# A change to a kernel

A Trainium2 kernel in Tile. Each change is traced through the code before it is run; then its result is given, and at the end why.

## The inputs

From the reference program:

~~~python
D_MODEL = 1024
BATCH = 1
SEQ = 1024
DEPTH = 1
N_MIXERS = 2
POOL_EXPAND = 2
D_POOL = POOL_EXPAND * D_MODEL
POOL_WINDOWS = (2, 4, 8, 16)
N_POOL_GROUPS = len(POOL_WINDOWS)
POOL_GROUP = D_POOL // N_POOL_GROUPS
HEAD_DIM = 64
N_HEADS = D_MODEL // HEAD_DIM
N_KV = 4
HPG = N_HEADS // N_KV
D_ATT = N_HEADS * HEAD_DIM
D_KV = N_KV * HEAD_DIM
N_BRANCH = 3
CMP_BLOCK = 32
CMP_STRIDE = 16
CMP_HIDDEN = 4 * HEAD_DIM
SEL_BLOCK = 64
SEL_TOPN = 8
WINDOW = 256
Q_BLOCK = 64
NSA_SPLITS = (D_ATT, D_KV, D_KV, D_KV, D_KV, D_KV, D_KV, D_ATT, N_BRANCH * N_HEADS)
NSA_VALUE_SLOTS = (2, 4, 6)
D_NSA_IN = sum(NSA_SPLITS)
N_POOL_LAYERS = (DEPTH + N_MIXERS - 1) // N_MIXERS
N_NSA_LAYERS = DEPTH // N_MIXERS
DN_ALPHA = (2.0 * DEPTH) ** 0.25
DN_BETA = (8.0 * DEPTH) ** -0.25
LN_EPS = 1e-5
NEG_INF = -1e30
FORCE_SCORE = 1e9
DEPTH_2 = 2
GRID_W = 64
CTX_LEN = 256
N_HEADS_2 = D_MODEL // HEAD_DIM
A_KV_HEADS = 4
A_GROUPS = N_HEADS_2 // A_KV_HEADS
A_WINDOW = 128
A_BLOCK = 128
def setup_inputs(seed=0):
    out = dict(first_inputs(seed))
    for name, value in second_inputs(seed + 1).items():
        if name != "x":
            out[name + "_2"] = value
    return out
def setup_inputs(seed=0):
    import zlib
    import numpy as np
    out = dict(_drawn_inputs(seed))
    spreads = {}
    factors = {'ln_b': 2.734,
     'pool_scale': 79.561,
     'b_ada_2': 8.0,
     'a_sink_2': 44.691,
     'b_rel_bias_2': 4.474,
     'ctx_2': 2.864}
    for name, (base, spread) in spreads.items():
        noise = np.random.default_rng([zlib.crc32(name.encode()), seed]).standard_normal(out[name].shape)
        drawn = base * np.exp(spread * noise) if base else spread * noise
        out[name] = __import__('jax').numpy.asarray(drawn.astype(out[name].dtype))
    for name, factor in factors.items():
        out[name] = (out[name] * factor).astype(out[name].dtype)
    return out
~~~

## The kernel

This version passes the check below. Parts that the changes do not touch are left out, as marked.

~~~python
import itertools
from contextlib import ExitStack
import numpy as np
import concourse.bass as bass
import concourse.tile as tile
from concourse import mybir
F32 = mybir.dt.float32
F32R = mybir.dt.float32r
AF = mybir.ActivationFunctionType
OP = mybir.AluOpType
PSUM = bass.MemoryType.PSUM
DRAM = bass.MemoryType.DRAM
P = 128
D = 1024
S = 1024
C = 256
KT = D // P
HD = 64
H = 16
KV = 4
WINDOWS = (2, 4, 8, 16)
EPS = 1e-5
ALPHA1 = 2.0 ** 0.25
ALPHA2 = 4.0 ** 0.25
NEG = -1e30
HALO = 16
BT_LEN = 489
SPILLED = 8
P_SLOTS = 21
CTX_RATE = 0.7
GROUPS = ((0, 3), (3, 6), (6, 8))
R_GA, R_BA, R_GATEA, R_SCA, R_SHCA, R_GATECA, R_GB, R_BB, R_GATEB, R_GCB, R_BCB = range(11)
def f32(ap):
    return ap.bitcast(F32)
def pump(gen, n):
    for _ in range(n):
        if next(gen, StopIteration) is StopIteration:
            return
def chain(*gens):
    for g in gens:
        yield from g
def mix(a, b, n):
    live = [a, b]
    while live:
        for g, k in ((a, n), (b, 1)):
            for _ in range(k):
                if g in live and next(g, StopIteration) is StopIteration:
                    live.remove(g)
        yield
def drive(main, fill, rate):
    due = 0.0
    for _ in main:
        due += rate
        while due >= 1.0:
            due -= 1.0
            if next(fill, StopIteration) is StopIteration:
                rate = due = 0.0
class Kernel:
    def __init__(self, ctx, tc, io, dbg=None):
        self.ctx, self.tc, self.nc, self.io = ctx, tc, tc.nc, io
        self.dbg = dbg or {}
    def pool(self, stack, name, bufs=1, space=None):
        kw = {} if space is None else {"space": space}
        return stack.enter_context(
            self.tc.tile_pool(name=name, bufs=bufs, reuse_waits="tile", **kw)
        )
    def mm(self, out, lhsT, rhs, start, stop):
        self.nc.tensor.matmul(out, lhsT, rhs, start=start, stop=stop)
    def split(self, hi, lo, src, lo_eng):
        self.nc.scalar.copy(hi, src)
        lo_eng.tensor_tensor(lo, src, f32(hi), op=OP.subtract)
    def load_w(self, src):
        nc = self.nc
        raw = self.wp.tile([P, 512], F32, name="w_raw", tag="wr")
        nc.sync.dma_start(raw, src)
        hi = self.wp.tile([P, 512], F32R, name="w_hi", tag="wh")
        lo = self.wp.tile([P, 512], F32R, name="w_lo", tag="wl")
        self.split(hi, lo, raw, next(self.lo_eng))
        return hi, lo
    def mm3(self, outs, wh, wl, first, last):
        for ps, xh, _ in outs:
            self.mm(ps, wh, xh, first, False)
        for ps, _, xl in outs:
            self.mm(ps, wh, xl, False, False)
        for ps, xh, _ in outs:
            self.mm(ps, wl, xh, False, last)
    def proj(self, w, outs, nk=KT):
        for half in range(nk // 4):
            hi, lo = self.load_w(w[:, half * 512:(half + 1) * 512])
            for k in range(4):
                kt = half * 4 + k
                sl = slice(k * P, (k + 1) * P)
                self.mm3([(ps, xh(kt), xl(kt)) for ps, xh, xl in outs],
                         hi[:, sl], lo[:, sl], kt == 0, kt == nk - 1)
                yield
    def u_slices(self, c0, c1):
        return (lambda kt: self.UH[:, kt, c0:c1]), (lambda kt: self.UL[:, kt, c0:c1])
    def proj_seq(self, w, psum_tile, done):
        ws = [self.load_w(w[:, h * 512:(h + 1) * 512]) for h in range(2)]
        for c in range(2):
            ps = psum_tile()
            xh, xl = self.u_slices(c * 512, (c + 1) * 512)
            for kt in range(KT):
                hi, lo = ws[kt // 4]
                sl = slice((kt % 4) * P, (kt % 4 + 1) * P)
                self.mm3([(ps, xh(kt), xl(kt))], hi[:, sl], lo[:, sl], kt == 0, kt == KT - 1)
                yield
            done(c, ps)
            yield
    def row(self, pool, src, name, **kw):
        t = pool.tile([P, D], F32, name=name, **kw)
        self.nc.sync.dma_start(t, src.partition_broadcast(P))
        return t
    def transpose_split(self, src, trp, hi_of, lo_of, tag="tr"):
        nc = self.nc
        for b in range(2):
            pt = trp.tile([P, 4, P], F32, name="tr", tag=tag)
            for j in range(4):
                k = 4 * b + j
                nc.tensor.transpose(pt[:, j, :], src[:, k * P:(k + 1) * P], self.ident)
            hi = hi_of(b)
            nc.scalar.copy(hi, pt)
            nc.vector.tensor_tensor(lo_of(b), pt, f32(hi), op=OP.subtract)
    def normalise(self, r, out):
        nc, sm = self.nc, self.small
        st = sm.tile([P, 2, 6], F32, name="bn_st", tag="bn_st")
        for b in range(2):
            nc.vector.bn_stats(st[:, b, :], r[:, b * 512:(b + 1) * 512])
        mv = sm.tile([P, 4], F32, name="bn_mv", tag="bn_mv")
        nc.vector.bn_aggr(mv[:, 0:2], st)
        nc.vector.tensor_scalar(mv[:, 2:3], mv[:, 1:2], EPS, None, op0=OP.add)
        nc.gpsimd.tensor_tensor(mv[:, 2:3], mv[:, 2:3], self.mhalf, op=OP.pow)
        nc.vector.scalar_tensor_tensor(mv[:, 3:4], mv[:, 0:1], -1.0, mv[:, 2:3], op0=OP.mult, op1=OP.mult)
        nc.scalar.activation(out, r, AF.Identity, bias=mv[:, 3:4], scale=mv[:, 2:3])
    def silu2(self, out, z):
        nc = self.nc
        nc.scalar.activation(out, z, AF.Tanh, scale=0.5)
        nc.vector.scalar_tensor_tensor(out, out, 1.0, z, op0=OP.add, op1=OP.mult)
    def setup(self):
        nc, io, ctx = self.nc, self.io, self.ctx
        cp = self.cp = self.pool(ctx, "const")
        self.small = self.pool(ctx, "small", 4)
        self.up = self.pool(ctx, "u")
        self.wp = self.pool(ctx, "w", 4)
        self.dram = self.pool(ctx, "scratch", space=DRAM)
        self.ident = cp.tile([P, P], F32, name="ident")
        nc.sync.dma_start(self.ident, io["ident"])
        self.mhalf = cp.tile([P, 1], F32, name="mhalf")
        nc.vector.memset(self.mhalf, -0.5)
        self.ones = cp.tile([P, 2], F32R, name="ones")
        nc.vector.memset(f32(self.ones), 1.0)
        self.negsink = cp.tile([P, H], F32, name="negsink")
        nc.sync.dma_start(self.negsink, io["sink"].partition_broadcast(P))
        nc.vector.tensor_scalar(self.negsink, self.negsink, -1.0, None, op0=OP.mult)
        self.hscale = cp.tile([P, 16], F32, name="hscale")
        nc.sync.dma_start(self.hscale, io["pool_scale"])
        nc.vector.tensor_scalar(self.hscale, self.hscale, 0.5, None, op0=OP.mult)
        self.cinv = cp.tile([P, 16], F32, name="cinv")
        nc.sync.dma_start(self.cinv, io["cinv"])
        cc = cp.tile([P, 16], F32, name="cc")
        nc.sync.dma_start(cc, io["cvec"])
        self.sc = cp.tile([P, 16], F32, name="sc")
        self.silu2(self.sc, cc)
        nc.vector.tensor_scalar(self.sc, self.sc, 0.5, None, op0=OP.mult)
        d = self.dram
        self.rows = d.tile([11, D], F32, name="rows")
        self.x1s = d.tile([S, D], F32, name="x1s")
        self.hs = d.tile([S, D], F32, name="hs")
        self.kca = d.tile([KV, P, 768], F32, name="kca")
        self.kcb = d.tile([H, P, 768], F32, name="kcb")
        self.gsp = d.tile([SPILLED, P, S], F32, name="gsp")
        self.osp = d.tile([2, KT, 2, P, S], F32, name="osp")
    def new_u(self):
        self.UH = self.up.tile([P, KT, S], F32R, name="UH", tag="UH")
        self.UL = self.up.tile([P, KT, S], F32R, name="UL", tag="UL")
    def ada(self, layer, sp, ax):
        nc, io = self.nc, self.io
        got = {}
        for part in range(3):
            who = (0, 1) if layer == 0 or part < 2 else (0,)
            acc = [sp.tile([P, D], F32, name=f"acc{w}", tag="s") for w in who]
            for kt in range(KT):
                raw = sp.tile([P, D], F32, name="ada_w", tag="s")
                nc.sync.dma_start(raw, io["w_ada"][layer, part, kt])
                for w in who:
                    col = self.sc[:, w * 8 + kt:w * 8 + kt + 1]
                    if kt == 0:
                        nc.vector.tensor_scalar(acc[w], raw, col, None, op0=OP.mult)
                    else:
                        nc.vector.scalar_tensor_tensor(acc[w], raw, col, acc[w], op0=OP.mult, op1=OP.add)
                yield
            brow = sp.tile([1, D], F32, name="brow", tag="s")
            nc.sync.dma_start(brow, io["b_ada"][layer, part:part + 1, :])
            for w in who:
                res = sp.tile([1, D], F32, name=f"ada{part}{w}", tag="s")
                for b in range(2):
                    hl = sp.tile([P, 2, 512], F32R, name="ada_hl", tag="s")
                    a = acc[w][:, b * 512:(b + 1) * 512]
                    self.split(hl[:, 0, :], hl[:, 1, :], a, nc.gpsimd)
                    ps = ax.tile([P, 512], F32, name="ada_ps", tag="ax")
                    self.mm(ps[0:2, :], self.ones, hl[:, 0, :], True, False)
                    self.mm(ps[0:2, :], self.ones, hl[:, 1, :], False, True)
                    nc.vector.scalar_tensor_tensor(
                        res[:, b * 512:(b + 1) * 512], ps[0:1, :], 1.0 if part == 1 else 0.0,
                        brow[:, b * 512:(b + 1) * 512], op0=OP.add, op1=OP.add)
                got[part, w] = res
                yield
            if part == 1:
                for w in who:
                    sh, s1 = got.pop((0, w)), got.pop((1, w))
                    if layer == 0 and w == 1:
                        nc.sync.dma_start(self.rows[R_SCA:R_SCA + 1], s1)
                        nc.sync.dma_start(self.rows[R_SHCA:R_SHCA + 1], sh)
                        continue
                    g = sp.tile([1, D], F32, name="ada_g", tag="s")
                    b_ = sp.tile([1, D], F32, name="ada_b", tag="s")
                    ln = 2 if layer == 0 else 0
                    nc.sync.dma_start(g, io["lng"][ln:ln + 1])
                    nc.sync.dma_start(b_, io["lnb"][ln:ln + 1])
                    nc.gpsimd.tensor_tensor(g, g, s1, op=OP.mult)
                    nc.gpsimd.tensor_tensor(b_, b_, s1, op=OP.mult)
                    nc.gpsimd.tensor_tensor(b_, b_, sh, op=OP.add)
                    rg, rb = {(0, 0): (R_GA, R_BA), (1, 0): (R_GB, R_BB), (1, 1): (R_GCB, R_BCB)}[layer, w]
                    nc.sync.dma_start(self.rows[rg:rg + 1], g)
                    nc.sync.dma_start(self.rows[rb:rb + 1], b_)
                yield
            if part == 2:
                for w in who:
                    r = {(0, 0): R_GATEA, (0, 1): R_GATECA, (1, 0): R_GATEB}[layer, w]
                    nc.sync.dma_start(self.rows[r:r + 1], got.pop((2, w)))
                yield
    def load_x(self):
        nc, io = self.nc, self.io
        for kt in range(KT):
            for b in range(2):
                raw = self.wp.tile([P, 512], F32, name="x_raw", tag="wr")
                sl = slice(b * 512, (b + 1) * 512)
                nc.sync.dma_start(raw, io["xT"][kt * P:(kt + 1) * P, sl])
                self.split(self.UH[:, kt, sl], self.UL[:, kt, sl], raw, nc.vector)
    def both(self, pj):
        ps = [pj.tile([P, 512], F32, name="pj", tag="pj") for _ in range(2)]
        outs = [(ps[c],) + self.u_slices(c * 512, (c + 1) * 512) for c in range(2)]
        return ps, outs
    def pool_u(self, g, ct, sp, pu, pj):
        nc = self.nc
        w = WINDOWS[g]
        ps, outs = self.both(pj)
        yield from self.proj(self.io["w_in"][g * 4 + ct], outs)
        N = HALO + S
        u = pu.tile([P, N], F32, name="pool_u", tag="pu")
# ... lines 251 to 254 left out
        bufs = [pu.tile([P, N], F32, name=f"pool_s{i}", tag="pu") for i in range(2)]
# ... lines 256 to 263 left out
        ed = self.small.tile([P, 16], F32, name="edge", tag="edge")
        nc.vector.tensor_tensor(ed[:, :e], cur[:, HALO:HALO + e], self.cinv[:, :e], op=OP.mult)
        nc.vector.tensor_tensor(m[:, :e], ed[:, :e], u[:, HALO:HALO + e], op=OP.subtract)
        mh = sp.tile([P, S], F32R, name="m_hi", tag="s")
        ml = sp.tile([P, S], F32R, name="m_lo", tag="s")
        self.split(mh, ml, m, nc.gpsimd)
        return mh, ml
    def pool_group(self, g, sp, pu, pj):
        nc, io = self.nc, self.io
        ms = []
        for ct in range(4):
            ms.append((yield from self.pool_u(g, ct, sp, pu, pj)))
        for ct in range(4):
            ps, outs = self.both(pj)
            yield from self.proj(io["w_in"][16 + g * 4 + ct], outs)
            z = pu.tile([P, HALO + S], F32, name="pool_z", tag="pu")
            for c in range(2):
                self.silu2(z[:, c * 512:(c + 1) * 512], ps[c])
            ps = [pj.tile([P, 512], F32, name="pj", tag="pj") for _ in range(2)]
            outs = [(ps[c], (lambda kt, c=c: ms[kt][0][:, c * 512:(c + 1) * 512]),
                     (lambda kt, c=c: ms[kt][1][:, c * 512:(c + 1) * 512])) for c in range(2)]
            yield from self.proj(io["w_grp"][g * 4 + ct], outs, nk=4)
            col = g * 4 + ct
            gt = sp.tile([P, S], F32, name=f"gT{col}", tag="s")
            for c in range(2):
                sl = slice(c * 512, (c + 1) * 512)
                nc.vector.scalar_tensor_tensor(gt[:, sl], ps[c], self.hscale[:, col:col + 1], z[:, sl],
                                               op0=OP.mult, op1=OP.mult)
            if col < SPILLED:
                nc.sync.dma_start(self.gsp[col], gt)
            self.gT.append(gt)
    def pool_out(self, ps, sp, pu):
        nc, io = self.nc, self.io
        rg, rb = (self.row(sp, io[n][2], f"row_{n}", tag="s") for n in ("lng", "lnb"))
        rga, rba = (self.row(sp, self.rows[i], f"row{i}", tag="s") for i in (R_GA, R_BA))
        self.new_u()
        for t0, t1 in GROUPS:
            n = t1 - t0
            acc = [ps.tile([P, D], F32, name="acc", tag="acc", bufs=3) for _ in range(n)]
            order = list(range(SPILLED, 16)) + list(range(SPILLED))
            for kt in order:
                gs = pu.tile([P, 2, 384], F32R, name="gs", tag="pu")
                if kt < SPILLED:
                    g = sp.tile([P, 512], F32, name="g_in", tag="h", bufs=8)[:, :n * P]
# ... lines 308 to 319 left out
            for t in range(n):
                tok = slice((t0 + t) * P, (t0 + t + 1) * P)
                x = sp.tile([P, D], F32, name="x_tok", tag="s")
# ... lines 323 to 325 left out
                x1 = sp.tile([P, D], F32, name="x1", tag="s")
# ... lines 327 to 329 left out
                nc.vector.tensor_tensor(x, x, rga, op=OP.mult)
                nc.vector.tensor_tensor(x, x, rba, op=OP.add)
                self.transpose_split(x, ps, lambda b: self.UH[:, 4 * b:4 * b + 4, tok],
                                     lambda b: self.UL[:, 4 * b:4 * b + 4, tok])
    def ctx_path(self, sp, cj, ax):
        nc, io = self.nc, self.io
        small = self.small
        half = lambda name: [sp.tile([P, 4, C], F32R, name=f"{name}{b}", tag="s") for b in range(2)]
        def turned(x, h, l, t):
            cols = slice(t * P, (t + 1) * P)
            self.transpose_split(x, ax, lambda b: h[b][:, :, cols], lambda b: l[b][:, :, cols], tag="ax")
        sc, sh = (self.row(sp, self.rows[i], f"ctx_row{i}", tag="s") for i in (R_SCA, R_SHCA))
        uh, ul = half("uch"), half("ucl")
        for t in range(2):
            x = sp.tile([P, D], F32, name="ctx_tok", tag="s")
# ... lines 345 to 349 left out
        def cproj(w):
            ps = cj.tile([P, 512], F32, name="cj", tag="cj")
            yield from self.proj(w, [(ps[:, :C], lambda kt: uh[kt // 4][:, kt % 4, :],
                                      lambda kt: ul[kt // 4][:, kt % 4, :])])
            return ps[:, :C]
        def keys_values(wk, wv, name):
            kc = [sp.tile([P, 768], F32R, name=f"{name}{j}", tag="s") for j in range(4)]
            for t in range(2):
                ps = yield from cproj(wk[t])
                for e in range(2):
                    self.dup_keys(kc[2 * t + e][:, 0:C], kc[2 * t + e][:, C:2 * C], ps, e)
            ws = [self.load_w(wv[:, h * 512:(h + 1) * 512]) for h in range(4)]
            for t in range(2):
                ps = cj.tile([P, 512], F32, name="cj", tag="cj")[:, :C]
                cols = slice(t * P, (t + 1) * P)
                yield from self.values(ws, lambda kt: (uh[kt // 4][:, kt % 4, cols], ul[kt // 4][:, kt % 4, cols]), ps)
                for j in range(4):
                    o = kc[j][:, 512 + t * P:512 + (t + 1) * P]
                    src = ps[:, j * HD:(j + 1) * HD]
                    self.split(o[:, 0:HD], o[:, HD:P], src, nc.vector)
            return kc
        kc = yield from keys_values(io["a_k"], io["a_v"], "kc")
        for j in range(KV):
            nc.sync.dma_start(self.kca[j], f32(kc[j]))
        oc = [sp.tile([P, 4, C], F32, name=f"oc{b}", tag="s") for b in range(2)]
        def qproj(hp):
            ps = yield from cproj(io["a_q"][hp])
            q = sp.tile([P, 2, C], F32R, name="qc", tag="h", bufs=8)
            for e in range(2):
                a, b = e * HD, (1 - e) * HD
                self.split(q[a:a + HD, e, :], q[b:b + HD, e, :], ps[a:a + HD, :], nc.vector)
            return q
        q = yield from qproj(0)
        for hp in range(KT):
# ... lines 384 to 386 left out
            for i in range(2):
                s = ax.tile([P, 2, C], F32, name="sc", tag="ax")
# ... lines 389 to 392 left out
                st = small.tile([P, 8], F32, name="cst", tag="cst")
# ... lines 394 to 397 left out
                p = sp.tile([P, 2, C], F32, name="pc", tag="h", bufs=8)
# ... lines 399 to 409 left out
            sg = sp.tile([P, C], F32, name="sgc", tag="h", bufs=8)
# ... lines 411 to 413 left out
            for i in range(2):
                p = units[i]
                pt = ax.tile([P, 2, 2, P], F32, name="ptc", tag="ax")
# ... lines 417 to 419 left out
                hl = sp.tile([P, 2, 2, 256], F32R, name="ptc_hl", tag="s")
                src = pt.rearrange("p k j q -> p k (j q)")
                self.split(hl[:, 0], hl[:, 1], src, nc.vector)
                o = ax.tile([P, 256], F32, name="oc_ps", tag="ax")
# ... lines 424 to 427 left out
                tmp = small.tile([HD, 256], F32, name="otmp", tag="otmp", bufs=2)
# ... lines 429 to 438 left out
        ys = [sp.tile([P, D], F32, name="ctx_y", tag="s") for _ in range(2)]
        for c in range(2):
            sl = slice(c * 512, (c + 1) * 512)
            acc = [ax.tile([P, 512], F32, name="acc_c", tag="ax") for _ in range(2)]
            for kt in range(KT):
                wh, wl = self.load_w(io["a_out"][kt, :, sl])
# ... lines 445 to 452 left out
        rg, rb = (self.row(sp, self.rows[i], f"ctx_row{i}", tag="s") for i in (R_GCB, R_BCB))
        uh, ul = half("ubh"), half("ubl")
        for t in range(2):
            x = sp.tile([P, D], F32, name="ctx_tok", tag="s")
# ... lines 457 to 463 left out
        for h in range(4):
            kc = yield from keys_values(io["b_k"][2 * h:2 * h + 2], io["b_v"][h], "kcb")
            for j in range(4):
                nc.sync.dma_start(self.kcb[h * 4 + j], f32(kc[j]))
    def dup_keys(self, hi, lo, src, e):
        nc = self.nc
        a, b = e * HD, (1 - e) * HD
        nc.scalar.copy(hi[a:a + HD, :], src[a:a + HD, :])
        nc.scalar.copy(hi[b:b + HD, :], src[a:a + HD, :])
        nc.vector.tensor_tensor(lo[a:a + HD, :], src[a:a + HD, :], f32(hi[a:a + HD, :]), op=OP.subtract)
        nc.vector.tensor_tensor(lo[b:b + HD, :], src[a:a + HD, :], f32(hi[a:a + HD, :]), op=OP.subtract)
    def values(self, ws, x_of, ps):
        for kt in range(KT):
            hi, lo = ws[kt // 2]
            sl = slice((kt % 2) * 256, (kt % 2 + 1) * 256)
            xh, xl = x_of(kt)
            self.mm(ps, xh, hi[:, sl], kt == 0, False)
            self.mm(ps, xh, lo[:, sl], False, False)
            self.mm(ps, xl, hi[:, sl], False, kt == KT - 1)
            if kt % 2:
                yield
    def rope(self, c, ps, out, rp):
        nc = self.nc
        sl = slice(c * 512, (c + 1) * 512)
        x = rp.tile([P, 512], F32, name="rp_x", tag="rp")
        nc.scalar.copy(x, ps)
        xs = rp.tile([P, 512], F32, name="rp_s", tag="rp")
        for qd in range(4):
            o = (qd ^ 1) * 32
            nc.sync.dma_start(xs[o:o + 32, :], x[qd * 32:(qd + 1) * 32, :])
        nc.vector.tensor_tensor(out, ps, self.cos[:, sl], op=OP.mult)
        nc.gpsimd.tensor_tensor(xs, xs, self.sin[:, sl], op=OP.mult)
        nc.gpsimd.tensor_tensor(out, out, xs, op=OP.add)
    def scores(self, q, blocks, kc, kh, kl, mask, ctx_first, init, st, j, ps, lp, scale):
        nc = self.nc
        b0, b1 = blocks
        W = (b1 - b0) * P
        n = W + C
        s = ps.tile([P, D], F32, name="s", tag="s", bufs=2)
# ... lines 503 to 512 left out
        sp = lp.tile([P, 642], F32, name="sp", tag="sp", bufs=self.sp_bufs)
# ... lines 514 to 525 left out
    def attend(self, weights, v_of, ps, lp):
        nc = self.nc
        (w0, o0), (w1, o1) = weights
        at = [{k: i for i, k in enumerate(o)} for o in (o0, o1)]
# ... lines 530 to 532 left out
        banks, cols = [[]], 0
# ... lines 534 to 541 left out
        for bank in banks:
            pt = ps.tile([P, 512], F32, name="pt", tag="pt", bufs=self.pt_bufs)
# ... lines 544 to 551 left out
            hl = lp.tile([P, 2, 512], F32R, name="pt_hl", tag="pth", bufs=self.pth_bufs)
# ... lines 553 to 555 left out
        o = ps.tile([P, 256], F32, name="o", tag="o", bufs=1)
        for i, (k, j0, j1, hl, c0) in enumerate(parts):
# ... lines 558 to 562 left out
        tmp = self.small.tile([HD, 256], F32, name="otmp", tag="otmp", bufs=2)
        nc.scalar.copy(tmp, o[HD:P, :])
        return o, tmp
    def a_unit(self, hp, i, qs, kh, kl, kc, vt, ot, ps, lp):
# ... lines 567 to 569 left out
        st = self.small.tile([P, 6], F32, name="ast", tag="ast")
# ... lines 571 to 581 left out
    def spill_o(self, layer, hp, ot, lp):
        nc = self.nc
        for c in range(2):
            sl = slice(c * 512, (c + 1) * 512)
            hi = lp.tile([P, 512], F32R, name="o_hi", tag="og", bufs=2)
            lo = lp.tile([P, 512], F32R, name="o_lo", tag="og", bufs=2)
            self.split(hi, lo, ot[:, sl], nc.gpsimd)
            nc.sync.dma_start(self.osp[layer, hp, 0][:, sl], f32(hi))
            nc.sync.dma_start(self.osp[layer, hp, 1][:, sl], f32(lo))
    def layer_a(self, ps, lp):
        nc, io = self.nc, self.io
        self.pt_bufs, self.pth_bufs, self.sp_bufs = 2, 3, 4
        self.cos = lp.tile([P, S], F32, name="cos", tag="cos")
        self.sin = lp.tile([P, S], F32, name="sin", tag="sin")
        self.maska = lp.tile([P, 640], F32, name="maska", tag="maska")
        self.mask7 = lp.tile([P, 512], F32, name="mask7", tag="mask7")
        for t in ("cos", "sin", "maska", "mask7"):
            nc.sync.dma_start(getattr(self, t), io[t])
        vt = lp.tile([P, 8, KV, P], F32R, name="vt", tag="vt")
        pj = lambda: ps.tile([P, 512], F32, name="pj", tag="pj", bufs=1)
        wide = lambda: ps.tile([P, D], F32, name="s", tag="s", bufs=2)[:, 0:512]
        kr, kcs, kk = {}, {}, {}
        def k_job(t, tile_of):
            r = lp.tile([P, S], F32, name="k_r", tag="kr", bufs=1)
            yield from self.proj_seq(io["a_k"][t], tile_of,
                                     lambda c, x: self.rope(c, x, r[:, c * 512:(c + 1) * 512], lp_rp))
            kr[t] = r
        def kv_job(j):
            kh = lp.tile([P, S], F32R, name="kh", tag="k", bufs=4)
            kl = lp.tile([P, S], F32R, name="kl", tag="k", bufs=4)
            kc = lp.tile([P, 768], F32R, name="kc", tag="kc", bufs=2)
            nc.sync.dma_start(f32(kc), self.kca[j])
            for c in range(2):
                sl = slice(c * 512, (c + 1) * 512)
                self.dup_keys(kh[:, sl], kl[:, sl], kr[j // 2][:, sl], j % 2)
                yield
            kk[j] = (kh, kl, kc)
        def q_job(hp, tile_of):
            q = [lp.tile([P, S], F32R, name=f"q{e}", tag="q", bufs=4) for e in range(2)]
            def done(c, x):
                r = lp.tile([P, 512], F32, name="q_r", tag="rp", bufs=3)
                self.rope(c, x, r, lp_rp)
                sl = slice(c * 512, (c + 1) * 512)
                for e in range(2):
                    a, b = e * HD, (1 - e) * HD
                    self.split(q[e][a:a + HD, sl], q[e][b:b + HD, sl], r[a:a + HD, :], nc.gpsimd)
            yield from self.proj_seq(io["a_q"][hp], tile_of, done)
            qq[hp] = q
        def g_job(hp):
            gg[hp] = []
            def done(c, x):
                sg = lp.tile([P, 512], F32, name="sg", tag="sg", bufs=2)
                self.silu2(sg, x)
                gg[hp].append(sg)
            yield from self.proj_seq(io["a_g"][hp], pj, done)
        class RP:
            tile = staticmethod(lambda shape, dt, name, tag: lp.tile(shape, dt, name=name, tag=tag, bufs=3))
# ... lines 639 to 642 left out
        ws = [self.load_w(io["a_v"][:, h * 512:(h + 1) * 512]) for h in range(4)]
# ... lines 644 to 651 left out
        for hp in range(KT):
# ... lines 653 to 660 left out
            ot = lp.tile([P, S], F32, name="ot", tag="ot", bufs=2)
# ... lines 662 to 671 left out
    def strip_rows(self, t, s):
        return t.rearrange("(r s c) d -> s r c d", r=16, s=8)[s]
    def out_a(self, ps, lp):
        nc, io = self.nc, self.io
        rg, rb = (self.row(lp, io[n][0], f"row_{n}", tag="rows", bufs=5) for n in ("lng", "lnb"))
        gate, rgb, rbb = (self.row(lp, self.rows[i], f"row{i}", tag="rows", bufs=5) for i in (R_GATEA, R_GB, R_BB))
        oh, ol = [], []
        for kt in range(KT):
            for lst, e in ((oh, 0), (ol, 1)):
                t = lp.tile([P, S], F32R, name=f"o{e}_{kt}", tag="o", bufs=16)
# ... lines 682 to 684 left out
        for t0, t1 in GROUPS:
            n = t1 - t0
            acc = [ps.tile([P, D], F32, name="acc", tag="acc", bufs=3) for _ in range(n)]
# ... lines 688 to 696 left out
            for t in range(n):
                s = t0 + t
                tok = slice(s * P, (s + 1) * P)
                x = lp.tile([P, D], F32, name="res", tag="ln", bufs=5)
                nc.sync.dma_start(x, self.strip_rows(self.x1s, s))
                y = lp.tile([P, D], F32, name="y", tag="ln", bufs=5)
# ... lines 703 to 712 left out
    def b_unit(self, h, u, hb, em, kc, vt, ot, ps, lp):
# ... lines 714 to 717 left out
        st = self.small.tile([P, 6], F32, name="ast", tag="ast")
# ... lines 719 to 727 left out
    def layer_b(self, ps, lp):
        nc, io = self.nc, self.io
        self.pt_bufs, self.pth_bufs, self.sp_bufs = 2, 3, 4
        hb, ems = [], []
        maskb = lp.tile([P, 640], F32, name="maskb", tag="maskb")
        nc.sync.dma_start(maskb, io["maskb"])
        for e in range(2):
            hb.append([lp.tile([P, S], F32R, name=f"{n}{e}", tag=f"{n}{e}") for n in ("q", "kh", "kl")])
            em = [lp.tile([P, 640], F32, name=f"e_int{e}", tag=f"e_int{e}"),
                  lp.tile([P, 768], F32, name=f"e_edge{e}", tag=f"e_edge{e}")]
# ... lines 738 to 740 left out
        pj = lambda: ps.tile([P, 512], F32, name="pj", tag="pj", bufs=1)
        wide = lambda: ps.tile([P, D], F32, name="s", tag="s", bufs=2)[:, 0:512]
        stg, gg, vv, heads = {}, {}, {}, {}
        def stage_job(p, tile_of):
            t = {}
            stg[p] = t
            for n, scale in (("q", 0.125), ("k", 1.0)):
                t[n] = lp.tile([P, S], F32, name=f"{n}_st", tag="stg", bufs=2)
                def done(c, x, n=n, scale=scale):
                    nc.scalar.activation(t[n][:, c * 512:(c + 1) * 512], x, AF.Copy, scale=scale)
                yield from self.proj_seq(io[f"b_{n}"][p], tile_of, done)
        def head_job(h):
# ... lines 753 to 756 left out
            kc = lp.tile([P, 768], F32R, name="kc", tag="kc", bufs=2)
            nc.sync.dma_start(f32(kc), self.kcb[h])
            bt = lp.tile([P, BT_LEN], F32, name="bt", tag="bt", bufs=1)
# ... lines 760 to 775 left out
        def g_job(p):
            gg[p] = []
            def done(c, x):
                sg = lp.tile([P, 512], F32, name="sg", tag="sg", bufs=2)
                self.silu2(sg, x)
                gg[p].append(sg)
            yield from self.proj_seq(io["b_g"][p], pj, done)
        def v_job(ch, tile_of):
            t = [lp.tile([P, 8, 2, P], F32R, name="vt", tag="vt", bufs=3) for _ in range(2)]
# ... lines 785 to 797 left out
        for p in range(KT):
# ... lines 799 to 805 left out
            ot = lp.tile([P, S], F32, name="ot", tag="ot", bufs=2)
# ... lines 807 to 823 left out
    def out_b(self, ps, lp):
        nc, io = self.nc, self.io
        rg, rb = (self.row(lp, io[n][1], f"row_{n}", tag="rows", bufs=3) for n in ("lng", "lnb"))
        gate = self.row(lp, self.rows[R_GATEB], "row_gate", tag="rows", bufs=3)
        self.new_u()
        for kt in range(KT):
            nc.sync.dma_start(f32(self.UH)[:, kt, :], self.osp[1, kt, 0])
            nc.sync.dma_start(f32(self.UL)[:, kt, :], self.osp[1, kt, 1])
        wh = lp.tile([P, KT, D], F32R, name="bo_hi", tag="bo_hi")
        wl = lp.tile([P, KT, D], F32R, name="bo_lo", tag="bo_lo")
        for kt in range(KT):
            for c in range(2):
                sl = slice(c * 512, (c + 1) * 512)
                raw = self.wp.tile([P, 512], F32, name="w_raw", tag="wr")
# ... lines 838 to 840 left out
        for s in range(8):
            tok = slice(s * P, (s + 1) * P)
            acc = ps.tile([P, D], F32, name="acc", tag="acc", bufs=3)
# ... lines 844 to 850 left out
            x = lp.tile([P, D], F32, name="res", tag="ln", bufs=4)
            nc.sync.dma_start(x, self.hs[tok, :])
            y = lp.tile([P, D], F32, name="y", tag="ln", bufs=4)
# ... lines 854 to 859 left out
    def run(self):
        nc, io = self.nc, self.io
        self.lo_eng = itertools.cycle((nc.gpsimd, nc.vector))
        self.setup()
        with ExitStack() as st:
            sp = self.pool(st, "p_s", P_SLOTS)
            pu = self.pool(st, "p_u", 3)
            with ExitStack() as st2:
                pj = self.pool(st2, "ps_pj", 4, PSUM)
                ax = self.pool(st2, "ps_ax", 3, PSUM)
                cj = self.pool(st2, "ps_cj", 1, PSUM)
                self.gT = []
                self.new_u()
                self.load_x()
                drive(self.pool_group(0, sp, pu, pj), self.ada(0, sp, ax), 0.5)
                fill = mix(self.ctx_path(sp, cj, ax), self.ada(1, sp, ax), 4)
                for g in range(1, 4):
                    drive(self.pool_group(g, sp, pu, pj), fill, CTX_RATE)
                for _ in fill:
                    pass
            with ExitStack() as st2:
                self.pool_out(self.pool(st2, "ps_out", 2, PSUM), sp, pu)
        for part in (self.layer_a, self.out_a, self.layer_b, self.out_b):
# ... lines 883 to 887 left out
def pack_cm(w):
    k, n = w.shape
    return w.reshape(k // P, P, n // P, P).transpose(2, 1, 0, 3).reshape(n // P, P, k)
def pack_tm(w):
    k, n = w.shape
    return w.reshape(k // P, P, n).transpose(1, 0, 2).reshape(P, (k // P) * n)
def constants():
# ... lines 895 to 899 left out
    out["cos"] = np.tile(np.cos(ang), (4, 1)).astype(np.float32)
# ... lines 901 to 908 left out
    rows = np.where((r >= rs) & (r < rs + 8), 0.0, NEG)[:, None, None, :, None]
    c, k = np.arange(8)[:, None, None], np.arange(24).reshape(3, 8)
    cols = np.where((k >= c) & (k < c + 16), 0.0, NEG)[None, :, :, None, :]
    full = np.broadcast_to(np.minimum(rows, cols), (16, 8, 3, 16, 8)).reshape(P, 384)
    rows = np.broadcast_to(rows, (16, 8, 2, 16, 8)).reshape(P, 256)
    out["maskb"] = np.concatenate([full, rows], 1).astype(np.float32)
    return out
def layouts(i):
# ... lines 917 to 920 left out
    bq, bk, bv, bg = np.split(b, 4, axis=1)
    bias = np.pad(i["b_rel_bias_2"][0].reshape(H, 465), ((0, 0), (8 * 31, 8 * 31)))
    cols = lambda x, n: x.reshape(n, P).T
    out = {
        "x": i["x"][0], "xT": i["x"][0].T, "ctx": i["ctx_2"][0],
        "cvec": np.concatenate([cols(i["c_2"][0], 8), cols(i["c_ctx_2"], 8)], 1),
        "w_ada": i["w_ada_2"].reshape(2, KT, P, 3, D).transpose(0, 3, 1, 2, 4),
        "b_ada": i["b_ada_2"].reshape(2, 3, D),
        "lng": np.concatenate([i["ln_g_2"], i["ln_g"]], 0), "lnb": np.concatenate([i["ln_b_2"], i["ln_b"]], 0),
        "w_in": pack_cm(i["pool_w_in"][0]),
        "w_grp": np.concatenate([pack_cm(w) for w in i["pool_w_grp"][0]], 0),
        "pool_scale": cols(i["pool_scale"][0], 16),
        "w_out": i["pool_w_out"][0].reshape(16, P, D),
# ... lines 934 to 942 left out
def build(nc, arrays, out_ap, dbg=None):
    io = {n: nc.dram_tensor(f"in_{n}", a.shape, F32, kind="ExternalInput").ap() for n, a in arrays.items()}
    io["out"] = out_ap
    with ExitStack() as ctx:
        tc = ctx.enter_context(tile.TileContext(nc, schedule_with_timeline_sim=True))
        with ExitStack() as inner:
            Kernel(inner, tc, io, dbg).run()
def kernel(**inputs):
    import concourse.bacc as bacc
    from concourse.bass_utils import run_bass_kernel_spmd
    arrays = layouts({n: np.asarray(a) for n, a in inputs.items()})
    nc = bacc.Bacc("TRN2", target_bir_lowering=False, num_devices=1)
    out = nc.dram_tensor("out_dram", (S, D), F32, kind="ExternalOutput").ap()
    build(nc, arrays, out)
    r = run_bass_kernel_spmd(nc, [{f"in_{n}": a for n, a in arrays.items()}], core_ids=[0])
    return r.results[0]["out_dram"].reshape(1, S, D)
~~~

## The check

Each version is built for the chip and then run in the instruction-level simulator with its race detector on. The run must end, and the outputs must be finite and agree with the reference within bounds. A version can fail by a data race, a semaphore race, a deadlock, NaN or inf, wrong values, a read of memory that it has not written, or a refusal by the build. The simulator fills memory that was never written with NaN and refuses most reads of bytes that still belong to an earlier tile. Tile gives a tile its slot at its first write; tiles of one tag take their slots in the order in which the code first writes them, while other ready work may be reordered; a deadlock over slots is found when the kernel is built.

## Change 1, to the kernel above

~~~diff
--- before.py
+++ after.py
@@ -26,7 +26,8 @@
 HALO = 16
 BT_LEN = 489
 SPILLED = 8
-P_SLOTS = 21
+P_SLOTS = 18
+CW_BUFS = 2
 CTX_RATE = 0.7
 GROUPS = ((0, 3), (3, 6), (6, 8))
 R_GA, R_BA, R_GATEA, R_SCA, R_SHCA, R_GATECA, R_GB, R_BB, R_GATEB, R_GCB, R_BCB = range(11)
@@ -69,12 +70,13 @@
     def split(self, hi, lo, src, lo_eng):
         self.nc.scalar.copy(hi, src)
         lo_eng.tensor_tensor(lo, src, f32(hi), op=OP.subtract)
-    def load_w(self, src):
-        nc = self.nc
-        raw = self.wp.tile([P, 512], F32, name="w_raw", tag="wr")
+    def load_w(self, src, pool=None):
+        nc = self.nc
+        pool = pool or self.wp
+        raw = pool.tile([P, 512], F32, name="w_raw", tag="wr")
         nc.sync.dma_start(raw, src)
-        hi = self.wp.tile([P, 512], F32R, name="w_hi", tag="wh")
-        lo = self.wp.tile([P, 512], F32R, name="w_lo", tag="wl")
+        hi = pool.tile([P, 512], F32R, name="w_hi", tag="wh")
+        lo = pool.tile([P, 512], F32R, name="w_lo", tag="wl")
         self.split(hi, lo, raw, next(self.lo_eng))
         return hi, lo
     def mm3(self, outs, wh, wl, first, last):
@@ -84,9 +86,9 @@
             self.mm(ps, wh, xl, False, False)
         for ps, xh, _ in outs:
             self.mm(ps, wl, xh, False, last)
-    def proj(self, w, outs, nk=KT):
+    def proj(self, w, outs, nk=KT, pool=None):
         for half in range(nk // 4):
-            hi, lo = self.load_w(w[:, half * 512:(half + 1) * 512])
+            hi, lo = self.load_w(w[:, half * 512:(half + 1) * 512], pool)
             for k in range(4):
                 kt = half * 4 + k
                 sl = slice(k * P, (k + 1) * P)
@@ -147,8 +149,8 @@
         nc.sync.dma_start(self.ident, io["ident"])
         self.mhalf = cp.tile([P, 1], F32, name="mhalf")
         nc.vector.memset(self.mhalf, -0.5)
-        self.ones = cp.tile([P, 2], F32R, name="ones")
-        nc.vector.memset(f32(self.ones), 1.0)
+        self.ones = cp.tile([P, 1], F32, name="ones")
+        nc.vector.memset(self.ones, 1.0)
         self.negsink = cp.tile([P, H], F32, name="negsink")
         nc.sync.dma_start(self.negsink, io["sink"].partition_broadcast(P))
         nc.vector.tensor_scalar(self.negsink, self.negsink, -1.0, None, op0=OP.mult)
@@ -175,6 +177,16 @@
         self.UL = self.up.tile([P, KT, S], F32R, name="UL", tag="UL")
     def ada(self, layer, sp, ax):
         nc, io = self.nc, self.io
+        mul = lambda o, x, y: nc.gpsimd.tensor_tensor(o, x, y, op=OP.mult)
+        add = lambda o, x, y: nc.gpsimd.tensor_tensor(o, x, y, op=OP.add)
+        col = lambda i: self.vecs[:, i * 8:(i + 1) * 8]
+        r = lambda i: self.mods[:, i * 8:(i + 1) * 8]
+        def put(i, n):
+            t = ax.tile([P, 512], F32, name="mod_t", tag="ax")[0:8 * n, 0:P]
+            nc.tensor.transpose(t, self.mods[:, i * 8:(i + n) * 8], self.ident)
+            o = self.pm.tile([16, P], F32, name="mod_o", tag="mod_o", bufs=2)[0:8 * n, :]
+            nc.scalar.copy(o, t)
+            nc.sync.dma_start(self.rows[i:i + n].rearrange("r (k p) -> (r k) p", p=P), o)
         got = {}
         for part in range(3):
             who = (0, 1) if layer == 0 or part < 2 else (0,)
@@ -183,60 +195,46 @@
                 raw = sp.tile([P, D], F32, name="ada_w", tag="s")
                 nc.sync.dma_start(raw, io["w_ada"][layer, part, kt])
                 for w in who:
-                    col = self.sc[:, w * 8 + kt:w * 8 + kt + 1]
+                    c = self.sc[:, w * 8 + kt:w * 8 + kt + 1]
                     if kt == 0:
-                        nc.vector.tensor_scalar(acc[w], raw, col, None, op0=OP.mult)
+                        nc.vector.tensor_scalar(acc[w], raw, c, None, op0=OP.mult)
                     else:
-                        nc.vector.scalar_tensor_tensor(acc[w], raw, col, acc[w], op0=OP.mult, op1=OP.add)
+                        nc.vector.scalar_tensor_tensor(acc[w], raw, c, acc[w], op0=OP.mult, op1=OP.add)
                 yield
-            brow = sp.tile([1, D], F32, name="brow", tag="s")
-            nc.sync.dma_start(brow, io["b_ada"][layer, part:part + 1, :])
             for w in who:
-                res = sp.tile([1, D], F32, name=f"ada{part}{w}", tag="s")
-                for b in range(2):
-                    hl = sp.tile([P, 2, 512], F32R, name="ada_hl", tag="s")
-                    a = acc[w][:, b * 512:(b + 1) * 512]
-                    self.split(hl[:, 0, :], hl[:, 1, :], a, nc.gpsimd)
-                    ps = ax.tile([P, 512], F32, name="ada_ps", tag="ax")
-                    self.mm(ps[0:2, :], self.ones, hl[:, 0, :], True, False)
-                    self.mm(ps[0:2, :], self.ones, hl[:, 1, :], False, True)
-                    nc.vector.scalar_tensor_tensor(
-                        res[:, b * 512:(b + 1) * 512], ps[0:1, :], 1.0 if part == 1 else 0.0,
-                        brow[:, b * 512:(b + 1) * 512], op0=OP.add, op1=OP.add)
-                got[part, w] = res
+                ps = ax.tile([P, 512], F32, name="ada_ps", tag="ax")
+                for k in range(KT):
+                    self.mm(ps[:, k:k + 1], acc[w][:, k * P:(k + 1) * P], self.ones, True, True)
+                if part == 2:
+                    res = r({(0, 0): R_GATEA, (0, 1): R_GATECA, (1, 0): R_GATEB}[layer, w])
+                else:
+                    res = got[part, w] = self.pm.tile([P, 8], F32, name=f"ada{part}{w}", tag=f"ada{part}{w}")
+                nc.vector.scalar_tensor_tensor(res, ps[:, 0:8], 1.0 if part == 1 else 0.0, col(layer * 3 + part),
+                                               op0=OP.add, op1=OP.add)
+                if part == 2:
+                    put({(0, 0): R_GATEA, (0, 1): R_GATECA, (1, 0): R_GATEB}[layer, w], 1)
+                if part == 1:
+                    sh, s1 = got[0, w], got[1, w]
+                    if layer == 0 and w == 1:
+                        nc.gpsimd.tensor_copy(r(R_SCA), s1)
+                        nc.gpsimd.tensor_copy(r(R_SHCA), sh)
+                        put(R_SCA, 2)
+                    else:
+                        ln = 2 if layer == 0 else 0
+                        rg = {(0, 0): R_GA, (1, 0): R_GB, (1, 1): R_GCB}[layer, w]
+                        mul(r(rg), col(6 + ln), s1)
+                        mul(r(rg + 1), col(9 + ln), s1)
+                        add(r(rg + 1), r(rg + 1), sh)
+                        put(rg, 2)
                 yield
-            if part == 1:
-                for w in who:
-                    sh, s1 = got.pop((0, w)), got.pop((1, w))
-                    if layer == 0 and w == 1:
-                        nc.sync.dma_start(self.rows[R_SCA:R_SCA + 1], s1)
-                        nc.sync.dma_start(self.rows[R_SHCA:R_SHCA + 1], sh)
-                        continue
-                    g = sp.tile([1, D], F32, name="ada_g", tag="s")
-                    b_ = sp.tile([1, D], F32, name="ada_b", tag="s")
-                    ln = 2 if layer == 0 else 0
-                    nc.sync.dma_start(g, io["lng"][ln:ln + 1])
-                    nc.sync.dma_start(b_, io["lnb"][ln:ln + 1])
-                    nc.gpsimd.tensor_tensor(g, g, s1, op=OP.mult)
-                    nc.gpsimd.tensor_tensor(b_, b_, s1, op=OP.mult)
-                    nc.gpsimd.tensor_tensor(b_, b_, sh, op=OP.add)
-                    rg, rb = {(0, 0): (R_GA, R_BA), (1, 0): (R_GB, R_BB), (1, 1): (R_GCB, R_BCB)}[layer, w]
-                    nc.sync.dma_start(self.rows[rg:rg + 1], g)
-                    nc.sync.dma_start(self.rows[rb:rb + 1], b_)
-                yield
-            if part == 2:
-                for w in who:
-                    r = {(0, 0): R_GATEA, (0, 1): R_GATECA, (1, 0): R_GATEB}[layer, w]
-                    nc.sync.dma_start(self.rows[r:r + 1], got.pop((2, w)))
-                yield
-    def load_x(self):
+    def load_x(self, sp):
         nc, io = self.nc, self.io
         for kt in range(KT):
+            raw = sp.tile([P, S], F32, name="x_raw", tag="s")
+            nc.sync.dma_start(raw, io["xT"][kt * P:(kt + 1) * P, :])
             for b in range(2):
-                raw = self.wp.tile([P, 512], F32, name="x_raw", tag="wr")
                 sl = slice(b * 512, (b + 1) * 512)
-                nc.sync.dma_start(raw, io["xT"][kt * P:(kt + 1) * P, sl])
-                self.split(self.UH[:, kt, sl], self.UL[:, kt, sl], raw, nc.vector)
+                self.split(self.UH[:, kt, sl], self.UL[:, kt, sl], raw[:, sl], nc.vector if b else nc.gpsimd)
     def both(self, pj):
         ps = [pj.tile([P, 512], F32, name="pj", tag="pj") for _ in range(2)]
         outs = [(ps[c],) + self.u_slices(c * 512, (c + 1) * 512) for c in range(2)]
@@ -331,7 +329,7 @@
                 nc.vector.tensor_tensor(x, x, rba, op=OP.add)
                 self.transpose_split(x, ps, lambda b: self.UH[:, 4 * b:4 * b + 4, tok],
                                      lambda b: self.UL[:, 4 * b:4 * b + 4, tok])
-    def ctx_path(self, sp, cj, ax):
+    def ctx_path(self, sp, cj, ax, cw):
         nc, io = self.nc, self.io
         small = self.small
         half = lambda name: [sp.tile([P, 4, C], F32R, name=f"{name}{b}", tag="s") for b in range(2)]
@@ -350,7 +348,7 @@
         def cproj(w):
             ps = cj.tile([P, 512], F32, name="cj", tag="cj")
             yield from self.proj(w, [(ps[:, :C], lambda kt: uh[kt // 4][:, kt % 4, :],
-                                      lambda kt: ul[kt // 4][:, kt % 4, :])])
+                                      lambda kt: ul[kt // 4][:, kt % 4, :])], pool=cw)
             return ps[:, :C]
         def keys_values(wk, wv, name):
             kc = [sp.tile([P, 768], F32R, name=f"{name}{j}", tag="s") for j in range(4)]
@@ -358,7 +356,7 @@
                 ps = yield from cproj(wk[t])
                 for e in range(2):
                     self.dup_keys(kc[2 * t + e][:, 0:C], kc[2 * t + e][:, C:2 * C], ps, e)
-            ws = [self.load_w(wv[:, h * 512:(h + 1) * 512]) for h in range(4)]
+            ws = [self.load_w(wv[:, h * 512:(h + 1) * 512], cw) for h in range(4)]
             for t in range(2):
                 ps = cj.tile([P, 512], F32, name="cj", tag="cj")[:, :C]
                 cols = slice(t * P, (t + 1) * P)
@@ -441,7 +439,7 @@
             sl = slice(c * 512, (c + 1) * 512)
             acc = [ax.tile([P, 512], F32, name="acc_c", tag="ax") for _ in range(2)]
             for kt in range(KT):
-                wh, wl = self.load_w(io["a_out"][kt, :, sl])
+                wh, wl = self.load_w(io["a_out"][kt, :, sl], cw)
                 for t in range(2):
                     gh, gl = (a[kt // 4][:, kt % 4, t * P:(t + 1) * P] for a in (oh, ol))
                     self.mm(acc[t], gh, wh, kt == 0, False)
@@ -864,15 +862,20 @@
         with ExitStack() as st:
             sp = self.pool(st, "p_s", P_SLOTS)
             pu = self.pool(st, "p_u", 3)
+            cw = self.pool(st, "p_cw", CW_BUFS)
+            self.pm = self.pool(st, "p_m")
+            self.vecs = self.pm.tile([P, 96], F32, name="vecs")
+            nc.sync.dma_start(self.vecs, io["vecs"])
+            self.mods = self.pm.tile([P, 88], F32, name="mods")
             with ExitStack() as st2:
                 pj = self.pool(st2, "ps_pj", 4, PSUM)
                 ax = self.pool(st2, "ps_ax", 3, PSUM)
                 cj = self.pool(st2, "ps_cj", 1, PSUM)
                 self.gT = []
                 self.new_u()
-                self.load_x()
+                self.load_x(sp)
                 drive(self.pool_group(0, sp, pu, pj), self.ada(0, sp, ax), 0.5)
-                fill = mix(self.ctx_path(sp, cj, ax), self.ada(1, sp, ax), 4)
+                fill = mix(self.ctx_path(sp, cj, ax, cw), self.ada(1, sp, ax), 4)
                 for g in range(1, 4):
                     drive(self.pool_group(g, sp, pu, pj), fill, CTX_RATE)
                 for _ in fill:
@@ -921,12 +924,13 @@
     bq, bk, bv, bg = np.split(b, 4, axis=1)
     bias = np.pad(i["b_rel_bias_2"][0].reshape(H, 465), ((0, 0), (8 * 31, 8 * 31)))
     cols = lambda x, n: x.reshape(n, P).T
+    lng, lnb = (np.concatenate([i[n + "_2"], i[n]], 0) for n in ("ln_g", "ln_b"))
     out = {
         "x": i["x"][0], "xT": i["x"][0].T, "ctx": i["ctx_2"][0],
         "cvec": np.concatenate([cols(i["c_2"][0], 8), cols(i["c_ctx_2"], 8)], 1),
         "w_ada": i["w_ada_2"].reshape(2, KT, P, 3, D).transpose(0, 3, 1, 2, 4),
-        "b_ada": i["b_ada_2"].reshape(2, 3, D),
-        "lng": np.concatenate([i["ln_g_2"], i["ln_g"]], 0), "lnb": np.concatenate([i["ln_b_2"], i["ln_b"]], 0),
+        "vecs": np.concatenate([cols(r, 8) for r in (*i["b_ada_2"].reshape(6, D), *lng, *lnb)], 1),
+        "lng": lng, "lnb": lnb,
         "w_in": pack_cm(i["pool_w_in"][0]),
         "w_grp": np.concatenate([pack_cm(w) for w in i["pool_w_grp"][0]], 0),
         "pool_scale": cols(i["pool_scale"][0], 16),
~~~

### Trace

**1. The diff, hunk by hunk.**
- `P_SLOTS` goes 21 to 18 (tag `s` of `p_s`); `CW_BUFS = 2` is new.
- `load_w` and `proj` take `pool`; tags `wr`, `wh`, `wl` come from it, else from `self.wp` (4 slots).
- `self.ones` becomes [P, 1] F32.
- `ada`: column results [P, 8] replace rows [1, D]; `put` transposes `mods` columns through an `ax` bank and `mod_o` into `rows`.
- `load_x`: raw becomes [P, S] from `sp` tag `s`; low halves alternate between GpSimd and Vector.
- `ctx_path` takes `cw`; `cproj`, `ws` in `keys_values` and the `a_out` loads use it.
- `run`: new pools `p_cw` and `p_m`, tiles `vecs` and `mods`.
- `layouts`: `vecs` replaces `b_ada`.

**2. Does SBUF still hold it?** Bytes per partition while `p_s` is open, rounded to 32:
- const: 512+32+32+5×64 = 896.
- small: 4×(64+32+64+32+32) = 896, plus `otmp` 2×1024 = 2944.
- u: 65536; w: 4×6144 = 24576.
- p_s: 18×4096 = 73728, plus tag `h` 8×2048 = 16384.
- p_u: 3×4160 = 12480; p_cw: 2×6144 = 12288.
- p_m: 384+352+4×32+1024 = 1888.

The sum is 210720. The Trainium skill's SBUF page gives about 208 KiB usable, so about 2,100 remain. `ctx_path` and `pool_u` are partly left out, so tiles in unseen lines are not in this sum; the printed ones fit.

**3. Are the new matmuls in `ada` legal and right?** `self.mm(ps[:, k:k + 1], acc[w][:, k * P:(k + 1) * P], self.ones, True, True)` has lhsT [128, 128] F32, rhs [128, 1] F32 and output [128, 1] in PSUM. The result is the sum over partitions for channels k·128 to k·128+127, placed one per partition. Each of eight matmuls has start set in one bank. The PSUM page says that this clears bits and not data, and no column accumulates further, so columns 0 to 7 survive. Vector then reads `ps[:, 0:8]` as its one PSUM tensor input. GpSimd handles only `vecs`, `mods` and `ada` tiles, all SBUF. Closed.

**4. Do `put` and `vecs` carry the right indices?** `vecs` holds six `b_ada` rows, then three `lng`, then three `lnb`: 12×8 = 96 columns. `col(layer * 3 + part)` reaches 0..5; `col(6 + ln)` and `col(9 + ln)` with ln 2 or 0 give 8 and 11, or 6 and 9. `mods` has 11×8 = 88 columns. `put(rg, 2)` transposes [128, 16] to [16, 128], and `"r (k p) -> (r k) p"` matches row r·8+k. Each `put` follows the writes of exactly its columns: R_GA/R_BA, R_SCA/R_SHCA, R_GB/R_BB and R_GCB/R_BCB are adjacent in the numbering. No unwritten column is read.

**5. Do 18 slots of tag `s` suffice?** One group yields 4×8 + 4×12 = 80 times on printed lines. In group 0, `ada(0)` needs 30 steps and gets 40. In group 1, 0.7 per yield gives fill 22 at yield 32, after which `ms` holds 8. Each fill takes 4 context steps and one `ada` step.
- At fills 17 to 20, `ms` is 6 and `acc` is 2. The context path holds `uch`/`ucl` 4, the live part of `kc`, and `oc`. With two head pairs per KV head, `kc` would shrink as hp advances, giving about 8. With one transient the total is 17.
- At fills 23 to 28: 8 + 8 + one `acc` + one transient = 18.
- After `ada(1)`: 8 + 8 + `gt` = 17.
- In group 3: 8 `ms` + 8 `gT` = 16.

The middle counts rest on `ctx_path` lines that are left out, so this is tight but shows no overrun.

**6. Does `cw` with 2 slots serve `proj`?** In `cproj`, half 0 loads one pair, used for kt 0..3, and half 1 loads the second. At the next call the third pair waits for the matmuls of the first pair, which are earlier in code. In the `a_out` loop each pair is read within its own kt. Both close.

**7. Does `cw` with 2 slots serve `keys_values`?** The line is `ws = [self.load_w(wv[:, h * 512:(h + 1) * 512], cw) for h in range(4)]`. Four pairs `wh`/`wl` are written before any `values` call. `p_cw` is made with `CW_BUFS` = 2 and neither `tile` call gives its own `bufs`, so each tag has two slots.
- ws[0].hi and ws[1].hi take the two `wh` slots, once earlier `cproj` pairs are done.
- ws[2].hi is written by `nc.scalar.copy(hi, src)` and needs ws[0].hi to be released.

**8. When is ws[0] released?** In `values`, `hi, lo = ws[kt // 2]`: kt 0,1 use ws[0], 2,3 use ws[1], 4,5 use ws[2], 6,7 use ws[3]. It is called with the same `ws` for t=0 and t=1. So the last readers of ws[0] are the t=1 matmuls at kt 0 and 1.

Could those matmuls run early? They write a new `cj` tile, and `cj` is made with one buffer (`self.pool(st2, "ps_cj", 1, PSUM)`). That slot is free only after the t=0 result has been read by `self.split(o[:, 0:HD], ...)` for j 0..3. That result needs t=0 at kt 4..7, thus ws[2] and ws[3].

The cycle: ws[2] write → release of ws[0] → t=1, kt 0 matmul → `cj` slot → t=0 splits → t=0, kt 4 matmul → ws[2] write. No reordering breaks it, since every arc is a data or slot dependency. The lines of this cycle are all printed.

**9. Is it certainly reached, and were four slots there before?** The first `keys_values(io["a_k"], io["a_v"], "kc")` is on the unconditional context path, driven in group 1. Formerly `load_w` took `self.wp`, made with 4, which covers the four live pairs; that path is gone here.

**10. `load_x`.** Each raw [P, S] is 4096 bytes, written by one DMA and read by the four split instructions (two copies, two subtracts). It frees without any later allocation. Closed.

**11. Weighing.** Arithmetic, indices and space hold on the printed lines; tag `s` is close to its limit. The context value weights need four live pairs in a two-slot pool, with a cycle through the single `cj` bank on every schedule. The forecast is a deadlock over slots, found when the kernel is built.

Verdict before the run: it deadlocks (chance of passing: 3 in 100).

### Result

The version deadlocked.

~~~text
DeadlockException: Deadlock detected!
Tile w_hi_1313 (needed by I-1315, InstTensorCopy from kernel.py::71) is waiting for a slot of tag 'wh' of pool 'p_cw' (bufs=2); all of that tag's slots are held by w_hi_1301, w_hi_1307.
Tile w_raw_1446 (needed by I-1447, InstDMACopy from kernel.py::77) is waiting for a slot of tag 'wr' of pool 'p_cw' (bufs=2); all of that tag's slots are held by w_raw_1311, w_raw_1317.
Tile cj_1390 (needed by I-1391, InstMatmult from kernel.py::69) is waiting for a slot of tag 'cj' (without tag= or offset=, a tile's tag is its name) of pool 'ps_cj' (bufs=1); all of that tag's slots are held by cj_1323.
Tile w_hi_2987 (needed by I-2989, InstTensorCopy from kernel.py::71) is waiting for a slot of tag 'wh' of pool 'w' (bufs=4); all of that tag's slots are held by w_hi_2436, w_hi_2601, w_hi_2689, w_hi_2837.
Tile pool_s1_2188 (needed by I-2190, InstTensorTensor from kernel.py::257) is waiting for a slot of tag 'pu' of pool 'p_u' (bufs=3); all of that tag's slots are held by pool_s0_1883, pool_s0_2187, pool_u_2183.
Tile w_raw_3530 (needed by I-3531, InstDMACopy from kernel.py::77) is waiting for a slot of tag 'wr' of pool 'w' (bufs=4); all of that tag's slots are held by w_raw_2985, w_raw_3052, w_raw_3203, w_raw_3352.
Tile pj_2597 (needed by I-2605, InstMatmult from kernel.py::69) is waiting for a slot of tag 'pj' (without tag= or offset=, a tile's tag is its name) of pool 'ps_pj' (bufs=4); all of that tag's slots are held by pj_2199, pj_2200, pj_2432, pj_2433.
If the tiles on a line above must be live at the same time, raise bufs= for their tag or give some of them another tag.
  line 960, in kernel: build(nc, arrays, out)
  line 950, in build: with ExitStack() as ctx:
~~~

## Trying a fix

Steps 7 and 8 found it: `w_hi_1313` is ws[2].hi, the holders `w_hi_1301` and `w_hi_1307` are ws[0] and ws[1], and `cj_1390` waits behind `cj_1323`. A repair must let two pairs suffice; `CW_BUFS = 4` adds 12288 bytes against about 2,100.

~~~diff
--- before.py
+++ after.py
@@ -357,5 +357,5 @@
                 for e in range(2):
                     self.dup_keys(kc[2 * t + e][:, 0:C], kc[2 * t + e][:, C:2 * C], ps, e)
-            ws = [self.load_w(wv[:, h * 512:(h + 1) * 512], cw) for h in range(4)]
+            ws = lambda h: self.load_w(wv[:, h * 512:(h + 1) * 512], cw)
             for t in range(2):
                 ps = cj.tile([P, 512], F32, name="cj", tag="cj")[:, :C]
@@ -473,5 +473,6 @@
     def values(self, ws, x_of, ps):
         for kt in range(KT):
-            hi, lo = ws[kt // 2]
+            if kt % 2 == 0:
+                hi, lo = ws(kt // 2) if callable(ws) else ws[kt // 2]
             sl = slice((kt % 2) * 256, (kt % 2 + 1) * 256)
             xh, xl = x_of(kt)
~~~

Each context weight pair is now loaded just before its two kt steps and loaded again for t=1, so no pair stays live across the `cj` turnover. A third pair waits only for earlier matmuls. Callers that pass a list keep their behaviour. SBUF, yields and sums are unchanged. The remaining risk is tag `s`: 18 slots, counted at up to 18 live, partly on left-out lines, and a shortage there could have been hidden. Chance of passing: 80 in 100.

The patched version passed the check.

The pass confirms that two value-weight pairs suffice, and that 18 slots of tag `s` hold; it was not run on a chip. The patch cures the fault and gives up reuse: eight value-weight loads per `keys_values`, not four. "must let two pairs suffice" is too strong: the value weights could also be taken from `self.wp`, which has four slots, as in the passing kernel; that was not tried with this change. "Each context weight pair" covers the value weights; `cproj` and `a_out` are unchanged. Callers' lists rest partly on left-out lines. No printed place needs the same mending.

## Why change 1 failed

The deciding rule comes from the stated check and the message: while all slots of its tag are held, a tile waits until an earlier holder is released, so if the release of every holder itself depends on the waiting write, none ever comes. The passing kernel had the same four-load line, protected by `self.wp` with 4 slots.

On a chip. The build stops while the instructions are being ordered, so no program exists and nothing reaches a chip.

The trace in hindsight. The forecast of the trace was right. Steps 7 and 8 decided it, and they hold.

Steps 2 and 5 rested partly on left-out lines, and "would shrink as hp advances, giving about 8" is a guess. The message lists no wait on tag `s`, though a build that stops early would not settle that. The patched version leaves `P_SLOTS = 18` and the SBUF pools as they are, so its pass settles in favour of the change the doubt over space, and likewise the new `ada` arithmetic. For tag `s` it shows that 18 slots suffice. `values` still yields four times for each t, so the interleaving of yields that step 5 counted is kept, though its middle counts remain estimates.

To carry over. When loads move to a pool with fewer slots, count for each caller how many tiles of a tag are written before the first one's last reader. Then check whether that reader itself waits, through its data or for a slot such as a single PSUM buffer, on something that comes only after the blocked write.
